# A change to a kernel

A Trainium2 kernel in raw Bass. Each change is traced through the code before it is run; then its result is given, and at the end why.

## The inputs

From the reference program:

~~~python
D_MODEL = 1024
BATCH = 1
SEQ = 256
DEPTH = 1
HEAD_DIM = 64
N_HEADS_NA = 8
N_HEADS_DIL = 8
D_NA = N_HEADS_NA * HEAD_DIM
D_DIL = N_HEADS_DIL * HEAD_DIM
D_MIX = D_NA + D_DIL
GRID_W = 64
NA_ROWS_MAX = 8
NA_COLS = 16
DIL_CONFIGS = ((128, 1), (512, 4), (2048, 16))
Q_BLOCK = 128
PEER_HEADS = 8
PEER_NKEYS = 128
PEER_N = PEER_NKEYS * PEER_NKEYS
PEER_DKEY = 256
PEER_TOPK = 16
PEER_TOKEN_BLOCK = 128
EPS = 1e-6
DEPTH_2 = 2
D_MIX_2 = D_MODEL
GLA_HEADS = 4
GLA_DK = 64
GLA_DV = 128
GLA_WIDTH = GLA_HEADS * GLA_DV
GLA_KEY_WIDTH = GLA_HEADS * GLA_DK
GLA_GATE_RANK = 16
GLA_GATE_TEMP = 16.0
GLA_CHUNK = 64
MLA_HEADS = 4
MLA_NOPE = 128
MLA_ROPE = 64
MLA_QK = MLA_NOPE + MLA_ROPE
MLA_DV = 128
MLA_WIDTH = MLA_HEADS * MLA_DV
MLA_Q_RANK = 256
MLA_KV_RANK = 128
ROPE_THETA = 10000.0
IN_SPLITS = (GLA_KEY_WIDTH, GLA_KEY_WIDTH, GLA_WIDTH, GLA_GATE_RANK, GLA_WIDTH,
             MLA_Q_RANK, MLA_KV_RANK, MLA_ROPE, MLA_WIDTH)
D_IN = sum(IN_SPLITS)
def setup_inputs(seed=0):
    out = dict(first_inputs(seed))
    for name, value in second_inputs(seed + 1).items():
        if name != "x":
            out[name + "_2"] = value
    return out
def setup_inputs(seed=0):
    import zlib
    import numpy as np
    out = dict(_drawn_inputs(seed))
    spreads = {}
    factors = {'norm1_g': 2.939,
     'out_norm_na_g': 3.858,
     'out_norm_dil_g': 3.702,
     'b_gla_gate_2': 8.0,
     'gla_norm_g_2': 4.926,
     'mla_q_norm_g_2': 8.0,
     'mla_kv_norm_g_2': 8.0,
     'q_head_g_2': 8.0,
     'k_head_g_2': 8.0}
    for name, (base, spread) in spreads.items():
        noise = np.random.default_rng([zlib.crc32(name.encode()), seed]).standard_normal(out[name].shape)
        drawn = base * np.exp(spread * noise) if base else spread * noise
        out[name] = __import__('jax').numpy.asarray(drawn.astype(out[name].dtype))
    for name, factor in factors.items():
        out[name] = (out[name] * factor).astype(out[name].dtype)
    return out
~~~

## The kernel

This version passes the check below. Parts that the changes do not touch are left out, as marked.

~~~python
from contextlib import ExitStack
import numpy as np
import concourse.bass as bass
from concourse import mybir
ALU = mybir.AluOpType
ACT = mybir.ActivationFunctionType
F32 = mybir.dt.float32
BF16 = mybir.dt.bfloat16
U32 = mybir.dt.uint32
I32 = mybir.dt.int32
AX = mybir.AxisListType
P = 128
S = 256
NT = S // P
D = 1024
KD = D // P
# ... lines 17 to 22 left out
RPB_R, RPB_C = 15, 31
PH = 8
NKEY = 128
TOPK = 16
SLOTS = PH * TOPK
GROUP = 8
NG = NT * SLOTS // GROUP
PIECES = NT * PH // 2
GPP = NG // PIECES
# ... lines 32 to 43 left out
for _name, _w in (("ident", 128), ("flip", 128), ("na_window", 512), ("segment", 256), ("same_chunk", 128),
                  ("causal", 384), ("inv_freq", 32), ("iota", 16)):
# ... lines 46 to 48 left out
def shape_constants():
# ... lines 50 to 66 left out
    put("iota", np.broadcast_to(np.arange(16), (P, 16)))
# ... lines 68 to 70 left out
    slopes = 2.0 ** (-(np.arange(8) + 1.0))
    dil = slopes[None, :, None, None] * d[:, None] - logc[:, None]
    dil = np.where(count[:, None] > 0, dil, NEG).astype(np.float32)
    return c, np.ascontiguousarray(dil.reshape(P, -1))
class Banks:
    def __init__(self):
# ... lines 77 to 86 stand in the diff
        self.base = list(self.uses)
    def end_layer(self):
        self.per_layer = [u - b for u, b in zip(self.uses, self.base)]
    def before(self, name, layer):
        bank, n, in_layer = self.jobs[name]
        return bank, (layer * self.per_layer[bank] + n if in_layer else n)
ADA = [2, 3, 0, 1] + list(range(4, 12))
def front_schedule():
# ... lines 95 to 99 left out
    for h in range(NH + 2):
# ... lines 101 to 106 left out
        elif h < 10:
# ... lines 108 to 122 left out
        if h >= NH:
            out.append(("half", 0, h - NH, 0))
    return out + [("half", 1, t, 0) for t in range(NT)]
def router_schedule():
    return [("pq", 0), ("sc", 0, 0), ("pq", 1), ("pq", 2), ("pq", 3)] + [
        ("sc", t, ch) for ch in range(4) for t in range(NT) if (t, ch) != (0, 0)]
def y_schedule():
    out = [("ada", 10), ("oT", 1)]
    for t in range(NT):
        out += [("half", ch, t, 1) for ch in range(2)]
# ... lines 133 to 145 left out
def plan_banks():
# ... lines 147 to 153 left out
    for job in front_schedule():
# ... lines 155 to 158 left out
        elif kind == "block":
            if job[2] % 2 == 0:
                b.plan(("qk", i, job[2] // 2))
        elif kind == "v tile":
            b.plan(("v", i, job[2]))
        elif kind == "PV":
# ... lines 165 to 167 left out
        elif kind == "oT":
            for t in range(NT):
                b.plan(("oT", t, i))
        elif kind == "half":
            b.plan(("y", i, job[2]))
        elif kind in ("nab", "ada", "S", "PT"):
            b.plan(job)
    for job in y_schedule():
        if job[0] == "ada":
            b.plan(job)
# ... lines 178 to 183 stand in the diff
                for t in range(NT):
                    for g in range(2):
                        b.plan(("hT", t, g), None if t == 0 else 6 + g)
                    if t == 0:
                        for j in range(2):
                            b.plan(job + (j,))
                b.plan(("ada", 11))
                b.plan(("skT",))
            else:
                for j in range(2):
                    b.plan(job + (j,))
        else:
# ... lines 196 to 202 stand in the diff
        for g in range(2):
            b.plan(("zT", t, g))
        if t == 0:
            for j in range(2):
                b.plan(("gqk", j))
        b.plan(("c", t))
# ... lines 209 to 234 left out
    for kind, i in mla_schedule():
# ... lines 236 to 239 left out
        elif kind == "cT2":
# ... lines 241 to 251 left out
class Chain:
    def __init__(self, eng, sem):
        self.eng, self.sem, self.n, self.turn = eng, sem, 0, None
    def step(self, ins):
        ins.then_inc(self.sem, 1)
        self.n += 1
    def wait(self):
        self.eng.wait_ge(self.sem, self.n if self.turn is None else self.turn * self.per + self.n)
    def link(self, ins):
        self.step(ins)
        self.wait()
# ... lines 263 to 267 left out
def program(nc, x, c, ada_w, ada_b, norm1_g, w_in, na_rpb, out_norm_na_g, out_norm_dil_g, w_out, norm2_g,
            peer_wq, peer_subkeys, peer_u, peer_v, final_g, positions_2, norm_g_2, w_in_2, w_gla_gate_up_2,
            b_gla_gate_2, gla_norm_g_2, mla_q_norm_g_2, w_uq_2, mla_kv_norm_g_2, w_ukv_2, q_head_g_2,
            k_head_g_2, w_out_2, shape_const, dil_bias_const, out):
    ctx = ExitStack()
    with ctx:
        def sb(name, shape, dt=F32):
            return ctx.enter_context(nc.sbuf_tensor(name, shape, dt))
# ... lines 276 to 282 stand in the diff
        hT = sb("hT", [P, KD, S])
        modb = sb("modb", [P, 6, D])
        gains = sb("gains", [P, 3, D])
        R = sb("R", [P, 16384])
        vec_rows = sb("vec_rows", [24, P])
# ... lines 288 to 295 left out
        ids = sb("ids", [P, NT * SLOTS], U32)
        gates = sb("gates", [P, NT * SLOTS])
# ... lines 298 to 305 left out
        kept = ["ident", "segment", "same_chunk", "causal", "inv_freq", "iota"]
# ... lines 307 to 311 left out
        ident, segment, causal, inv_freq, iota = (where[n] for n in ("ident", "segment", "causal", "inv_freq", "iota"))
# ... lines 313 to 318 left out
        vrow = region(12288, NT, D)
        flip = start[:, 0:P]
        na_window = start[:, P:640].rearrange("p (t s) -> p t s", t=NT)
        na_raw = [hrow[:, :, :].rearrange("p a b -> p (a b)").rearrange("p (h s) -> p h s", h=8), region(14336, 8, S)]
# ... lines 323 to 326 left out
        scores = region(4096, PIECES, 4, NKEY)
        one_piece = region(8192, 4, NKEY)
        cand = region(8704, 2, TOPK * TOPK)
        hit = region(9216, 4, TOPK, TOPK)
        top_v = region(10240, 2, 2, TOPK)
        top_i = region(10304, 2, 2, TOPK, dt=U32)
        best_v = region(10368, 2, TOPK)
        best_j = region(10400, 2, TOPK, dt=U32)
        best_ab = region(10432, 2, 2, TOPK, dt=U32)
        picked = region(10496, 2, 2, TOPK)
        shifted = region(10560, 2, TOPK)
        ytmp = region(14336, 2, 512)
        urow = wring[:, 0:2, :].rearrange("p a (b d) -> p (a b) d", d=D)
        vgat = wring[:, 2:4, :].rearrange("p a (b d) -> p (a b) d", d=D)
        diag = hT[:, :, :].rearrange("p a b -> p (a b)").rearrange("p (s m) -> p s m", m=P)
        zeros = pT[:, 0, 0:P]
        ones = gates[:, 0:P]
# ... lines 344 to 394 left out
        a8 = small[:, 112:128].rearrange("p (b s) -> p b s", b=2)
# ... lines 396 to 401 left out
        gsum = small[:, 208:224]
# ... lines 403 to 405 left out
        bank_free = [sem(f"bank_free{i}") for i in range(8)]
# ... lines 407 to 422 left out
        rows_ready = sem("rows_ready")
# ... lines 424 to 426 left out
        x_ready = sem("x_ready")
        softmax_shift = sem("softmax_shift")
        gate_exp = sem("gate_exp")
        ids_ready = sem("ids_ready")
        u_landed = [sem(f"u_landed{i}") for i in range(GROUP)]
        v_landed = [sem(f"v_landed{i}") for i in range(GROUP)]
        u_free = sem("u_free")
# ... lines 434 to 445 left out
        def claim(pe, job, l=None):
            b, n = banks.before(job, l)
            if l is not None or n > 0:
                pe.wait_ge(bank_free[b], n)
            return bank[b]
        def full(ins, job):
            ins.then_inc(bank_full[banks.jobs[job][0]], 1)
        def await_full(eng, job, l=None):
            b, n = banks.before(job, l)
            eng.wait_ge(bank_full[b], n + 1)
            return bank[b]
        def free(ins, job):
            ins.then_inc(bank_free[banks.jobs[job][0]], 1)
        def drained(eng, job, l=None):
            b, n = banks.before(job, l)
            eng.wait_ge(bank_free[b], n + 1)
        def wait_alone(eng):
            eng.sem_inc(waits_passed, 1)
# ... lines 464 to 468 left out
        for job in ([("ada", i) for i in range(4)]
                    + [("qk", 0, 1), ("qk", 1, 1), ("ada", 4), ("v", 2, 1), ("qk", 3, 1), ("ada", 5), ("ada", 6),
                       ("qk", 4, 1), ("ada", 7), ("v", 5, 1), ("ada", 8), ("ada", 9), ("y", 0, 1), ("y", 1, 1),
                       ("pq", 0, 1), ("ada", 10), ("ada", 11), ("pq", 1, 1), ("pq", 2, 1), ("pq", 3, 1)]):
# ... lines 473 to 484 left out
        def landed2(eng, n, l):
            s = n % 4
            per = 16 * (DMAS2[s] + DMAS2[s + 4])
            here = 16 * sum(DMAS2[j] for j in range(s, n + 1, 4))
            eng.wait_ge(w_landed[s], l * per + 16 * W1_USES + here)
# ... lines 490 to 493 left out
        def _(sp):
            for n, (w, a, _) in enumerate(W1):
# ... lines 496 to 501 left out
                src, k = chunk_dram(w, 0, a, a + 512), 0
                if n < 4:
                    k = KD // 2
                    sp.dma_start(slot512(n)[:, 0:k, :], src[:, 0:k, :]).then_inc(first_half_landed[n], 16)
                sp.dma_start(slot512(n)[:, k:, :], src[:, k:, :]).then_inc(w_landed[n % 4], 16)
# ... lines 507 to 520 left out
            sp.wait_ge(u_free, NG * GROUP)
            sp.wait_ge(v_free, NG * GROUP - 6)
            for n in range(4):
                if n == 2:
                    sp.wait_ge(v_free, NG * GROUP)
# ... lines 526 to 536 left out
            sp.wait_ge(x_ready, NT * (3 + LAYERS))
            sp.dma_start(out[0].rearrange("(t p) d -> p t d", p=P), xrow[:, :, :]).then_inc(out_done, 16)
            sp.wait_ge(out_done, 16)
        @block.gpsimd
        def _(pool):
# ... lines 542 to 544 left out
            pool.dma_start(modb[0:1, 2:6, :].rearrange("p a b -> p (a b)"), ada_b[:, 2 * D:6 * D]).then_inc(adab_landed, 16)
# ... lines 546 to 550 left out
            for r in range(ROWS):
                pb, qt = 64 * (r % 2), r // 2
                for kr in range(ROWS):
                    src = bass.AP(na_rpb.tensor, (kr - r + 7) * RPB_C - 48, [[1, 64], [RPB_R * RPB_C, 8], [1, 64]])
                    pool.dma_start(na_raw[qt][pb:pb + 64, :, kr * GRID_W:(kr + 1) * GRID_W], src).then_inc(rpb_landed, 16)
# ... lines 556 to 571 left out
            def gather(dst, table, index, landed):
                wait_alone(pool)
                pool.indirect_dma_start(dst, None, table, bass.IndirectOffsetOnAxis(index, 0)).then_inc(landed, 16)
            def u_rows(n, s, first=False):
                if not first:
                    pool.wait_ge(u_free, (n - 1) * GROUP + s + 1)
                i = n * GROUP + s
                gather(urow[:, s, :], peer_u[0], ids[:, i:i + 1], u_landed[s])
            def v_rows(n, s):
                if n > 0:
                    pool.wait_ge(v_free, (n - 1) * GROUP + s + 1)
                elif s % (GROUP // 2) == 0:
                    await_full(pool, ("pq", 2 + s // (GROUP // 2), 1))
                i = n * GROUP + s
                gather(vgat[:, s, :], peer_v[0], ids[:, i:i + 1], v_landed[s])
            def piece(k):
                for n in range(k * GPP, (k + 1) * GPP):
                    ahead = n + 1
                    if ahead < NG and ahead % GPP == 0:
                        pool.wait_ge(ids_ready, ahead // GPP + 1)
                    for s in range(GROUP):
                        if ahead < NG:
                            u_rows(ahead, s)
                        v_rows(n, s)
            def inverse_rms(n, *norms):
# ... lines 597 to 600 left out
                chain.wait()
# ... lines 602 to 604 left out
                chain.wait()
                pool.sem_inc(inv_rms_ready, 1)
# ... lines 607 to 610 left out
            pool.wait_ge(rows_ready, 4 * NT)
            load_gains(0)
            pool.wait_ge(ids_ready, 1)
# ... lines 614 to 634 left out
        def _(act):
# ... lines 636 to 639 left out
            act.dma_start(xrow[:, :, :], x[0].rearrange("(t p) d -> p t d", p=P)).then_inc(x_landed, 16)
            act.dma_start(vec_rows[0:16, :], ada_b[0, 0:2 * D].rearrange("(k p) -> k p", p=P)).then_inc(vec_landed, 16)
# ... lines 642 to 650 left out
            def squares(srcs, cols, junk=junk1):
                for src, i in zip(srcs, cols):
                    w = int(np.prod(src.shape[1:]))
                    chain.link(act.activation(junk[:, 0:w], src, ACT.Square, accum_out=ss[:, i:i + 1]))
                act.sem_inc(squares_ready, 1)
            def rms(srcs, dim, cols, junk=junk1):
                for src, i in zip(srcs, cols):
                    w = int(np.prod(src.shape[1:]))
                    chain.link(act.activation(junk[:, 0:w], src, ACT.Square, accum_out=ss[:, i:i + 1]))
                a, b = cols[0], cols[-1] + 1
                chain.link(act.activation(ss[:, a:b], ss[:, a:b], ACT.Ln, scale=1.0 / dim, bias=eps))
                act.activation(rstd[:, a:b], ss[:, a:b], ACT.Exp, scale=-0.5).then_inc(rstd_ready, 1)
# ... lines 663 to 666 left out
            rms([xrow[:, t, :] for t in range(NT)], D, [0, 1], junk)
            def evac_T(kind, l=None, tiles=range(NT), groups=range(2)):
                for t in tiles:
                    for g in groups:
                        pb = await_full(act, (kind, t, g), l)
                        free(act.activation(hT[:, 4 * g:4 * g + 4, t * P:(t + 1) * P], quad(pb[:, :]), ACT.Copy), (kind, t, g))
            def ada_out(i):
                n = ADA[i]
                pb = await_full(act, ("ada", i))
                free(act.activation(modb[:, n // 2, (n % 2) * 512:(n % 2 + 1) * 512], pb[:, :], ACT.Copy), ("ada", i))
# ... lines 677 to 680 left out
            def evac_qk(n, j):
                pb = await_full(act, ("qk", n, j))
                i = {0: 0, 1: 4, 3: 8, 4: 12}[n] + 2 * j
                free(act.activation(qkT[:, i:i + 2, :].rearrange("p a b -> p (a b)"), pb[:, :], ACT.Copy,
                                    scale=-HD ** -0.5 if n in (0, 3) else 1.0), ("qk", n, j))
            def evac_v(n, t):
                pb = await_full(act, ("v", n, t))
                a = 0 if n == 2 else 512
                free(act.activation(vrow[:, t, a:a + 512], pb[:, :], ACT.Copy), ("v", n, t))
            def norm_heads(g):
                act.wait_ge(heads_ready, g + 1)
                squares([hrow[:, t, g * 512:(g + 1) * 512] for t in range(NT)], [2 * g, 2 * g + 1])
            def evac_oT(g):
                for t in range(NT):
                    pb = await_full(act, ("oT", t, g))
                    free(act.activation(hT[:, 4 * g:4 * g + 4, t * P:(t + 1) * P], quad(pb[:, :]), ACT.Copy), ("oT", t, g))
            for job in front_schedule():
# ... lines 698 to 701 left out
                elif kind == "v":
                    for t in range(NT):
                        evac_v(h, t)
                elif kind == "block" and job[2] % 2 == 1:
                    evac_qk(h, job[2] // 2)
                elif kind == "v tile":
                    evac_v(h, job[2])
                elif kind == "ada":
                    ada_out(h)
                elif kind == "S":
# ... lines 712 to 716 left out
                        act.activation(Em[:, h % 2, qt, :], Tm[:, h % 2, qt, :], ACT.Exp, scale=-1.0,
                                       bias=accmin[:, i:i + 1], accum_out=rsum[:, qt, h:h + 1]).then_inc(exp_ready, 1)
                elif kind == "norm":
                    norm_heads(0)
                elif kind == "oT":
                    evac_oT(0)
# ... lines 723 to 733 stand in the diff
                act.activation(shifted, shifted, ACT.Exp).then_inc(gate_exp, 1)
            def peer_group(n, b, first=False):
                act.wait_ge(u_free, (n + 1) * GROUP)
                act.activation(g8[:, b, :], a8[:, b, :], ACT.Gelu).then_inc(gelu_ready, 1)
                act.wait_ge(weights_ready, n + 1)
                for s in range(GROUP):
                    if not first:
                        act.wait_ge(v_free, (n - 2) * GROUP + s + 1)
                    act.activation(diag[:, b * GROUP + s, :], ident, ACT.Copy, scale=w8[:, b, s:s + 1]).then_inc(diag_ready, 1)
            for job in router_schedule():
                if job[0] == "pq":
                    ch = job[1]
                    for j in range(2):
                        pb = await_full(act, ("pq", ch, j))
                        i = 4 * ch + 2 * j
                        free(act.activation(pqT[:, i:i + 2, :].rearrange("p a b -> p (a b)"), pb[:, :], ACT.Copy), ("pq", ch, j))
                        if (ch, j) == (3, 1):
                            peer_group(0, 0, first=True)
                    if ch == 1:
                        exponentials_of_gates(0)
                else:
# ... lines 755 to 765 stand in the diff
                if t == 0:
                    rms([xrow[:, t, :]], D, [t])
# ... lines 768 to 779 stand in the diff
            evac_T("zT", 0, [0])
            norm_after(1)
            def layer(l, last=False):
                act.wait_ge(x_ready, l * NT + NT * 3)
                squares([xrow[:, 1, :]], [5], junk)
                evac_T("zT", l, [1])
                for t in range(NT):
                    pb = await_full(act, ("c", t), l)
                    chain.link(act.activation(junk[:, 0:QR], pb[:, 0:QR], ACT.Square, accum_out=ss[:, 6 + t:7 + t]))
                    chain.link(act.activation(junk[:, 0:KVR], pb[:, QR:QR + KVR], ACT.Square, accum_out=ss[:, 8 + t:9 + t]))
                    free(act.activation(crow[:, t, :], pb[:, 0:CW], ACT.Copy), ("c", t))
                    if t == 0:
                        for j in range(2):
                            pb = await_full(act, ("gqk", j), l)
                            dst = (gqT, gkT)[j]
                            free(act.activation(dst.rearrange("p a b -> p (a b)"), pb[:, :], ACT.Copy,
                                                scale=GDK ** -0.5 if j == 0 else 1.0), ("gqk", j))
                pb = await_full(act, ("lr",), l)
                free(act.activation(lrT[0:LR, :], pb[0:LR, 0:S], ACT.Copy), ("lr",))
                chain.wait()
                act.sem_inc(squares_ready, 1)
                for t in range(NT):
                    pb = await_full(act, ("cT", t), l)
                    free(act.activation(cqT[:, :, t * P:(t + 1) * P], pb[:, 0:384].rearrange("p (a b) -> p a b", a=3), ACT.Copy),
                         ("cT", t))
                def values(t):
                    pb = await_full(act, ("gv", t), l)
                    free(act.activation(gv[:, t, :], pb[:, :], ACT.Copy), ("gv", t))
# ... lines 808 to 812 left out
                chain.wait()
                gt = gtmp.rearrange("p a b -> p (a b)")
                chain.link(act.activation(gt, gt, ACT.Exp, scale=-1.0))
# ... lines 816 to 825 left out
                for t in range(NT):
                    chain.link(act.activation(junk[:, 0:ROPE], crow[:, t, QR + KVR:CW], ACT.Square,
                                              accum_out=ssh[:, 16 + t:17 + t]))
                    for hp in range(2):
                        pb = await_full(act, ("uq", t, hp), l)
                        for i in range(2):
                            h = 2 * hp + i
                            chain.link(act.activation(junk[:, 0:QK], pb[:, i * QK:(i + 1) * QK], ACT.Square,
                                                      accum_out=ssh[:, 4 * t + h:4 * t + h + 1]))
                        free(act.activation(qrow[:, t, 2 * hp:2 * hp + 2, :].rearrange("p a b -> p (a b)"),
                                            pb[:, 0:2 * QK], ACT.Copy), ("uq", t, hp))
                        pb = await_full(act, ("ukv", t, hp), l)
                        for i in range(2):
                            h = 2 * hp + i
                            chain.link(act.activation(junk[:, 0:NOPE], pb[:, i * 256:i * 256 + NOPE], ACT.Square,
                                                      accum_out=ssh[:, 8 + 4 * t + h:9 + 4 * t + h]))
                        free(act.activation(kvrow[:, t, 2 * hp:2 * hp + 2, :].rearrange("p a b -> p (a b)"),
                                            pb[:, :], ACT.Copy), ("ukv", t, hp))
                    if t == 0:
                        decays()
                    for h in range(MH):
                        i = 8 + 4 * t + h
                        if h == 0:
                            chain.wait()
                        chain.step(act.activation(ssh[:, i:i + 1], ssh[:, i:i + 1], ACT.Identity, bias=ssh[:, 16 + t:17 + t]))
                chain.wait()
                act.sem_inc(squares_ready, 1)
                values(1)
                for kind, dst in (("gg", silu_g), ("mg", silu_m)):
                    for t in range(NT):
                        pb = await_full(act, (kind, t), l)
                        free(act.activation(dst[:, t, :], pb[:, :], ACT.Silu), (kind, t))
                        if kind == "mg" and t == 0:
# ... lines 859 to 864 left out
                            chain.wait()
                            act.sem_inc(squares_ready, 1)
# ... lines 867 to 885 left out
                if not last:
                    act.wait_ge(x_ready, l * NT + NT * 3 + 1)
# ... lines 888 to 895 left out
        def _(pe):
            def transpose_tile(kind, t, rows_before, l=None):
                pe.wait_ge(rows_ready, rows_before + t + 1)
# ... lines 899 to 953 left out
            def neighbourhood_rows(n):
                pe.wait_ge(rpb_landed, 16 * ROWS * ROWS)
                pb = claim(pe, ("nab", n))
                qt, part = n // 4, n % 4
                full(pe.matmul(pb[:, :], flip, na_raw[qt][:, 2 * part:2 * part + 2, :].rearrange("p a b -> p (a b)"),
                               start=True, stop=True), ("nab", n))
            def output_half(ch, t, half):
                if ch == 0:
                    drained(pe, ("oT", t, half))
# ... lines 963 to 1005 left out
            def transpose_heads(g):
                for t in range(NT):
                    pe.wait_ge(rows_ready, NT * (g + 1) + t + 1)
# ... lines 1009 to 1081 left out
            def peer_group(n, b, t):
                pb = [bank[banks.jobs[("peer", t, half)][0]] for half in range(2)]
                for s in range(GROUP):
                    pe.wait_ge(v_landed[s], 16 * (n + 1) if isinstance(n, int) else n * 16 + 16)
                    pe.wait_ge(diag_ready, n * GROUP + s + 1)
                    for half in range(2):
                        last = pe.matmul(pb[half][:, :], diag[:, b * GROUP + s, :], vgat[:, s, half * 512:(half + 1) * 512],
                                         start=False, stop=False, skip_group_check=True)
                    last.then_inc(v_free, 1)
            pe.wait_ge(ids_ready, 1)
# ... lines 1092 to 1103 left out
            with pe.Fori(0, LAYERS) as l:
# ... lines 1105 to 1250 left out
                for t in range(NT):
                    pe.wait_ge(rows_ready, l * (2 * NT) + 5 * NT + t + 1)
# ... lines 1253 to 1260 left out
        def _(dve):
            chain = Chain(dve, dve_step)
            def bc(ap, *shape):
                return ap.to_broadcast([P, *shape])
            chain.step(dve.memset(eps, EPS))
            chain.wait()
            chain.link(dve.memset(ones, 1.0))
            dve.sem_inc(consts_set, 1)
            def sum_ada(i, steps=range(KD)):
# ... lines 1270 to 1272 left out
                for k in steps:
# ... lines 1274 to 1277 left out
                    chain.wait()
                    before = modb[:, n // 2, (n % 2) * 512:(n % 2 + 1) * 512] if k == 0 else acc
                    ins = dve.scalar_tensor_tensor(acc, w[:, k, :], csil[:, k:k + 1], before, ALU.mult, ALU.add)
# ... lines 1281 to 1287 left out
            for t in range(NT):
                dve.tensor_scalar(hrow[:, t, :], xrow[:, t, :], rstd[:, t:t + 1], None, ALU.mult).then_inc(rows_ready, 1)
# ... lines 1290 to 1292 left out
            for i in range(4):
# ... lines 1294 to 1304 left out
                chain.wait()
                dve.sem_inc(ada_summed, 1)
# ... lines 1307 to 1331 left out
            chain.wait()
            for s in range(2):
                chain.step(dve.tensor_scalar(turns[:, :, s, :], ang, 1 / (2 * np.pi), 0.25 * (1 - s), ALU.mult, ALU.add))
            chain.wait()
# ... lines 1336 to 1341 left out
            chain.wait()
# ... lines 1343 to 1347 left out
            def neighbourhood_bias(i):
                qt, part = i // 4, i % 4
# ... lines 1350 to 1352 left out
            def normalize(g):
# ... lines 1354 to 1362 left out
                dve.sem_inc(heads_ready, 1)
            def scale_heads(g):
                dve.wait_ge(inv_rms_ready, 1 + g)
                for t in range(NT):
                    a, i = slice(g * 512, (g + 1) * 512), 2 * g + t
                    dve.scalar_tensor_tensor(hrow[:, t, a], hrow[:, t, a], rstd[:, i:i + 1], gains[:, 2, a],
                                             ALU.mult, ALU.mult).then_inc(rows_ready, 1)
            dve.wait_ge(adab_landed, 16)
            for job in front_schedule():
# ... lines 1372 to 1374 left out
                elif kind == "S":
# ... lines 1376 to 1383 left out
                    for qt in range(NT):
                        i = 2 * (h % 2) + qt
                        ins = dve.tensor_tensor_reduce(Tm[:, h % 2, qt, :], pb[:, qt * S:(qt + 1) * S], bias[:, h, qt, :], 1.0, 3e38,
                                                       ALU.add, ALU.min, accmin[:, i:i + 1])
# ... lines 1388 to 1392 left out
                    chain.wait()
                    dve.sem_inc(masked_ready, 1)
                elif kind == "PT":
# ... lines 1396 to 1402 left out
                elif kind == "O":
                    normalize(h)
                elif kind == "scale":
                    dve.wait_ge(gains_landed, 48)
                    scale_heads(0)
                elif kind == "sum ada":
                    sum_ada(h, range(job[2], job[3]))
            scale_heads(1)
            def add_gated(job, gate, ch, t, i, ready=None):
                pb = await_full(dve, job)
                a = slice(ch * 512, (ch + 1) * 512)
                free(dve.tensor_tensor(ytmp[:, i, :], pb[:, :], modb[:, gate, a], ALU.mult), job)
                drained(dve, job)
                ins = dve.tensor_tensor(xrow[:, t, a], xrow[:, t, a], ytmp[:, i, :], ALU.add)
                if ready is None:
                    chain.link(ins)
                else:
                    ins.then_inc(ready, 1)
# ... lines 1421 to 1423 left out
            def modulated(t):
                dve.wait_ge(x_ready, t + 1)
                dve.wait_ge(inv_rms_ready, 3 + t)
                chain.link(dve.scalar_tensor_tensor(hrow[:, t, :], xrow[:, t, :], rstd[:, t:t + 1], modb[:, 4, :], ALU.mult, ALU.mult))
                dve.tensor_tensor(hrow[:, t, :], hrow[:, t, :], modb[:, 3, :], ALU.add).then_inc(rows_ready, 1)
            for t in range(NT):
                for ch in range(2):
                    add_gated(("y", ch, t), 2, ch, t, t, x_ready if ch == 1 else None)
                modulated(t)
            sum_ada(11)
            pb = await_full(dve, ("skT",))
            free(dve.tensor_copy(skT[:, :, :].rearrange("p a b -> p (a b)"), pb[:, 0:2 * P]), ("skT",))
            def steps_done():
# ... lines 1437 to 1523 stand in the diff
                    dve.wait_ge(rstd_ready, 2)
                else:
                    dve.wait_ge(inv_rms_ready, 5)
                dve.scalar_tensor_tensor(xrow[:, t, :], xrow[:, t, :], rstd[:, t:t + 1], gains[:, 0, :],
                                         ALU.mult, ALU.mult).then_inc(x_ready, 1)
            def layer_norm(l, t, rms_count, x_count):
                dve.wait_ge(gains2_landed, l * 128 + 128)
                if rms_count is None:
                    dve.wait_ge(rstd_ready, 3)
                else:
                    dve.wait_ge(inv_rms_ready, rms_count)
                dve.wait_ge(x_ready, x_count)
# ... lines 1536 to 1555 stand in the diff
                    drained(dve, ("c", t), l)
                dve.wait_ge(inv_rms_ready, l * 5 + 7)
                for t in range(NT):
                    chain.step(dve.scalar_tensor_tensor(crow[:, t, QR:QR + KVR], crow[:, t, QR:QR + KVR], rstd[:, 8 + t:9 + t], g_kv,
                                                        ALU.mult, ALU.mult))
                    chain.wait()
# ... lines 1562 to 1565 left out
                for a in range(2):
                    chain.step(dve.tensor_scalar(log_a[:, a, :], pb[:, a * S:(a + 1) * S], bgate[:, a:a + 1], 0.0, ALU.add, ALU.min))
                chain.wait()
                la = log_a.rearrange("p a b -> p (a b)")
                free(dve.tensor_tensor(la, la, gtmp.rearrange("p a b -> p (a b)"), ALU.subtract), ("gl",))
                drained(dve, ("gl",), l)
                for a in range(2):
                    chain.step(dve.tensor_tensor_scan(bcum[:, a, :], segment, log_a[:, a, :], 0.0, ALU.mult, ALU.add))
                chain.wait()
                dve.sem_inc(dve_to_act, 1)
                b4 = bcum.rearrange("p a (c i) -> p a c i", i=GCH)
                for a in range(2):
                    ins = dve.tensor_tensor(ke[:, a, :].rearrange("p (c i) -> p c i", i=GCH),
                                            bc(b4[:, a, :, GCH - 1:GCH], S // GCH, GCH), b4[:, a, :, :], ALU.subtract)
                    chain.step(ins)
                chain.wait()
                dve.sem_inc(dve_to_act, 1)
# ... lines 1583 to 1589 left out
                chain.wait()
                dve.sem_inc(dve_to_pe, 1)
# ... lines 1592 to 1597 left out
                for t in range(NT):
# ... lines 1599 to 1603 left out
                    chain.step(dve.tensor_tensor(qrow[:, t, :, :], qrow[:, t, :, :], bc(rq.unsqueeze(2), MH, QK), ALU.mult))
                    chain.step(dve.tensor_tensor(kvrow[:, t, :, 0:NOPE], kvrow[:, t, :, 0:NOPE], bc(rk.unsqueeze(2), MH, NOPE), ALU.mult))
                    chain.step(dve.tensor_tensor(kpe[:, t, :], crow[:, t, QR + KVR:CW], g_kh[:, NOPE:QK], ALU.mult))
                    chain.wait()
                    chain.step(dve.tensor_tensor(qrow[:, t, :, :], qrow[:, t, :, :], bc(g_qh.unsqueeze(1), MH, QK), ALU.mult))
                    chain.step(dve.tensor_tensor(kvrow[:, t, :, 0:NOPE], kvrow[:, t, :, 0:NOPE], bc(g_kh[:, 0:NOPE].unsqueeze(1), MH, NOPE), ALU.mult))
# ... lines 1610 to 1615 left out
                    chain.wait()
                    q1, q2 = qrow[:, t, :, NOPE:NOPE + HR], qrow[:, t, :, NOPE + HR:QK]
                    cb, sb_ = bc(cos.unsqueeze(1), MH, HR), bc(sin.unsqueeze(1), MH, HR)
# ... lines 1619 to 1625 left out
                    chain.wait()
# ... lines 1627 to 1629 left out
                    chain.wait()
                    dve.sem_inc(dve_to_pe, 1)
                for odd in range(2):
# ... lines 1633 to 1638 left out
                    dve.sem_inc(dve_to_pe, 1)
# ... lines 1640 to 1643 left out
                for i in (1, 2):
                    pb = await_full(dve, ("U", i), l)
                    for a in range(2):
                        ins = dve.scalar_tensor_tensor(state[:, i, a, :], state[:, i - 1, a, :], e4[:, a, i, GCH - 1:GCH],
# ... lines 1648 to 1653 left out
                    chain.wait()
                dve.sem_inc(dve_to_pe, 1)
# ... lines 1656 to 1668 left out
                chain.wait()
                dve.sem_inc(gains2_used, 1)
                dve.sem_inc(linear_out_ready, 1)
                for kind, h in mla_schedule():
                    if kind == "ms":
# ... lines 1674 to 1687 left out
                        chain.wait()
                        dve.sem_inc(m_masked, 1)
# ... lines 1690 to 1696 left out
                for t in range(NT):
# ... lines 1698 to 1703 left out
                    dve.tensor_tensor(o, o, silu_m[:, t, :], ALU.mult).then_inc(rows_ready, 1)
                for t in range(NT):
# ... lines 1706 to 1710 left out
                    dve.sem_inc(x_ready, 1)
# ... lines 1712 to 1738 left out
~~~

## The check

Each version is built for the chip and then run in the instruction-level simulator with its race detector on. The run must end, and the outputs must be finite and agree with the reference within bounds. A version can fail by a data race, a semaphore race, a deadlock, NaN or inf, wrong values, a read of memory that it has not written, or a refusal by the build. The simulator fills memory that was never written with NaN and refuses most reads of bytes that still belong to an earlier tile.

## Change 1, to the kernel above

~~~diff
--- before.py
+++ after.py
@@ -77,10 +77,11 @@
         self.uses = [0] * 8
         self.jobs = {}
         self.next = 0
+        self.width = 6
         self.base = None
     def plan(self, name, bank=None):
         if bank is None:
-            bank, self.next = self.next, (self.next + 1) % 6
+            bank, self.next = self.next, (self.next + 1) % self.width
         self.jobs[name] = (bank, self.uses[bank], self.base is not None)
         self.uses[bank] += 1
     def start_layer(self):
@@ -178,6 +179,7 @@
         elif job[0] == "oT":
             for t in range(NT):
                 b.plan(("oT", t, job[1]), 6 + t)
+    b.next, b.width = 0, 4
     for job in router_schedule():
         if job[0] == "pq":
             if job[1] == 0:
@@ -196,7 +198,9 @@
             b.plan(job)
     for t in range(NT):
         for half in range(2):
-            b.plan(("peer", t, half), 6 + half if t == 0 else 4 + half)
+            b.plan(("h", t, half), (4 if t == 0 else 0) + half)
+            b.plan(("peer", t, half), (6 if t == 0 else 2) + half)
+    b.width = 6
     b.next = 0
     b.start_layer()
     for t in range(NT):
@@ -276,7 +280,8 @@
         def sem(name):
             return ctx.enter_context(nc.semaphore(name))
         banks = plan_banks()
-        bank = [ctx.enter_context(nc.psum_tensor(f"bank{i}", [P, 512], F32)) for i in range(8)]
+        psum = ctx.enter_context(nc.psum_tensor("bank", [P, 8, 512], F32))
+        bank = [psum[:, i, :] for i in range(8)]
         wring = sb("wring", [P, 4, 4096])
         xrow = sb("xrow", [P, NT, D])
         hrow = sb("hrow", [P, NT, D])
@@ -723,11 +728,17 @@
             norm_heads(1)
             ada_out(10)
             evac_oT(1)
+            def rows_to_psum(t):
+                act.wait_ge(rows_ready, 3 * NT + t + 1)
+                for half in range(2):
+                    pb = claim(act, ("h", t, half))
+                    full(act.activation(pb[:, :], hrow[:, t, half * 512:(half + 1) * 512], ACT.Copy), ("h", t, half))
             for t in range(NT):
                 act.wait_ge(x_ready, t + 1)
                 squares([xrow[:, t, :]], [t])
             evac_T("hT")
             ada_out(11)
+            rows_to_psum(0)
             def exponentials_of_gates(k):
                 act.wait_ge(softmax_shift, k + 1)
                 wait_alone(act)
@@ -755,11 +766,16 @@
                     _, t, g = job
                     pb = await_full(act, job)
                     free(act.activation(scores[:, 4 * t + g, :, :].rearrange("p a b -> p (a b)"), pb[:, :], ACT.Copy), job)
-            def piece(k, first=False, last=False):
+            def piece(k, first=False, last=False, finish=False):
                 for b in range(GPP):
                     if not (first and b == 0):
                         peer_group(k * GPP + b, b % 2, first and b < 2)
-                    if b == (2 if first else 1) and not last:
+                    if finish and b == 1:
+                        norm_after(0)
+                    if finish and b == 2:
+                        act.wait_ge(x_ready, NT + 2)
+                        rms([xrow[:, 0, :]], D, [4])
+                    if b == (1 if first else 0) and not last:
                         exponentials_of_gates(k + 1)
             def norm_after(t):
                 act.wait_ge(x_ready, NT + 2 * t + 1)
@@ -768,12 +784,10 @@
                 else:
                     squares([xrow[:, t, :]], [t])
             piece(0, first=True)
+            rows_to_psum(1)
             with act.Fori(1, PIECES // NT) as k:
                 piece(k)
-            piece(PIECES // NT)
-            norm_after(0)
-            act.wait_ge(x_ready, NT + 2)
-            rms([xrow[:, 0, :]], D, [4])
+            piece(PIECES // NT, finish=True)
             with act.Fori(PIECES // NT + 1, PIECES - 1) as k:
                 piece(k)
             piece(PIECES - 1, last=True)
@@ -1437,87 +1451,114 @@
                 chain.wait()
                 if chain.turn is not None:
                     wait_alone(dve)
-            def top16(units):
+            halves = [(one_piece[:, j, :], top_v[:, j // 2, j % 2, :], top_i[:, j // 2, j % 2, :]) for j in range(4)]
+            pairs = [(cand[:, h, :], best_v[:, h, :], best_j[:, h, :]) for h in range(2)]
+            hit_rows = [P, 4, TOPK, TOPK]
+            def choose(k, part):
                 steps_done()
-                for src, v, i in units:
-                    chain.step(dve.max(v[:, 0:8], src))
-                steps_done()
-                for src, v, i in units:
-                    chain.step(dve.max_index(i[:, 0:8], v[:, 0:8], src))
-                steps_done()
-                for src, v, i in units:
-                    chain.step(dve.match_replace(src, v[:, 0:8], src, -3.0e38))
-                steps_done()
-                for src, v, i in units:
-                    chain.step(dve.max(v[:, 8:16], src))
-                steps_done()
-                for src, v, i in units:
-                    chain.step(dve.max_index(i[:, 8:16], v[:, 8:16], src))
-            def best_halves(k):
-                chain.wait()
-                chain.link(dve.tensor_copy(one_piece.rearrange("p a b -> p (a b)"),
-                                           scores[:, bass.ds(k, 1), :, :].rearrange("p o a b -> p (o a b)")))
-                top16([(one_piece[:, j, :], top_v[:, j // 2, j % 2, :], top_i[:, j // 2, j % 2, :]) for j in range(4)])
-            def best_pairs(k):
-                chain.wait()
-                chain.link(dve.tensor_tensor(cand.rearrange("p h (a b) -> p h a b", a=TOPK),
-                                             bc(top_v[:, :, 0, :].unsqueeze(3), 2, TOPK, TOPK),
-                                             bc(top_v[:, :, 1, :].unsqueeze(2), 2, TOPK, TOPK), ALU.add))
-                top16([(cand[:, h, :], best_v[:, h, :], best_j[:, h, :]) for h in range(2)])
-                chain.wait()
-                chain.step(dve.tensor_tensor(shifted, best_v, bc(best_v[:, :, 0:1], 2, TOPK), ALU.subtract))
-                chain.wait()
-                dve.sem_inc(softmax_shift, 1)
-                chain.step(dve.tensor_scalar(best_ab[:, :, 0, :], best_j, 4, None, ALU.logical_shift_right))
-                chain.step(dve.tensor_scalar(best_ab[:, :, 1, :], best_j, 15, None, ALU.bitwise_and))
-            def experts_and_gates(k):
-                chain.wait()
-                chain.link(dve.tensor_tensor(hit, bc(best_ab.rearrange("p h s k -> p (h s) k").unsqueeze(3), 4, TOPK, TOPK),
-                                             iota.unsqueeze(1).unsqueeze(1).to_broadcast([P, 4, TOPK, TOPK]), ALU.is_equal))
-                chain.link(dve.tensor_tensor(hit, hit, bc(top_i.rearrange("p h s k -> p (h s) k").unsqueeze(2), 4, TOPK, TOPK), ALU.mult))
-                chain.link(dve.tensor_reduce(picked.rearrange("p h s k -> p (h s k)"), hit.rearrange("p h k a -> p (h k) a"), AX.X, ALU.add))
+                units = halves if part < 6 else pairs
                 here = bass.ds(k * 2 * TOPK, 2 * TOPK)
-                chain.link(dve.scalar_tensor_tensor(ids[:, here].rearrange("p (h k) -> p h k", h=2), picked[:, :, 0, :],
-                                                    float(NKEY), picked[:, :, 1, :], ALU.mult, ALU.add))
-                dve.sem_inc(ids_ready, 1)
-                dve.wait_ge(gate_exp, k + 1)
-                wait_alone(dve)
-                chain.link(dve.tensor_reduce(gsum[:, 0:2], shifted, AX.X, ALU.add))
-                chain.link(dve.reciprocal(gsum[:, 8:10], gsum[:, 0:2]))
-                chain.step(dve.tensor_tensor(gates[:, here].rearrange("p (h k) -> p h k", h=2), shifted,
-                                             bc(gsum[:, 8:10].unsqueeze(2), 2, TOPK), ALU.mult))
+                if part == 0:
+                    chain.step(dve.tensor_copy(one_piece.rearrange("p a b -> p (a b)"),
+                                               scores[:, bass.ds(k, 1), :, :].rearrange("p o a b -> p (o a b)")))
+                elif part == 6:
+                    chain.step(dve.tensor_tensor(cand.rearrange("p h (a b) -> p h a b", a=TOPK),
+                                                 bc(top_v[:, :, 0, :].unsqueeze(3), 2, TOPK, TOPK),
+                                                 bc(top_v[:, :, 1, :].unsqueeze(2), 2, TOPK, TOPK), ALU.add))
+                elif part in (1, 7):
+                    for src, v, i in units:
+                        chain.step(dve.max(v[:, 0:8], src))
+                elif part in (2, 8):
+                    for src, v, i in units:
+                        chain.step(dve.max_index(i[:, 0:8], v[:, 0:8], src))
+                elif part in (3, 9):
+                    for src, v, i in units:
+                        chain.step(dve.match_replace(src, v[:, 0:8], src, -3.0e38))
+                elif part in (4, 10):
+                    for src, v, i in units:
+                        chain.step(dve.max(v[:, 8:16], src))
+                elif part in (5, 11):
+                    for src, v, i in units:
+                        chain.step(dve.max_index(i[:, 8:16], v[:, 8:16], src))
+                elif part == 12:
+                    chain.step(dve.tensor_scalar(best_ab[:, :, 0, :], best_j, 4, None, ALU.logical_shift_right))
+                    chain.step(dve.tensor_scalar(best_ab[:, :, 1, :], best_j, 15, None, ALU.bitwise_and))
+                    chain.step(dve.tensor_tensor(shifted, best_v, bc(best_v[:, :, 0:1], 2, TOPK), ALU.subtract))
+                    steps_done()
+                    dve.sem_inc(softmax_shift, 1)
+                elif part == 13:
+                    chain.step(dve.tensor_tensor(hit, bc(best_ab.rearrange("p h s k -> p (h s) k").unsqueeze(3), 4, TOPK, TOPK),
+                                                 iota.unsqueeze(1).unsqueeze(1).to_broadcast(hit_rows), ALU.is_equal))
+                elif part == 14:
+                    chain.step(dve.tensor_tensor(hit, hit, bc(top_i.rearrange("p h s k -> p (h s) k").unsqueeze(2), 4, TOPK, TOPK),
+                                                 ALU.mult))
+                elif part == 15:
+                    chain.step(dve.tensor_reduce(picked.rearrange("p h s k -> p (h s k)"), hit.rearrange("p h k a -> p (h k) a"),
+                                                 AX.X, ALU.add))
+                elif part == 16:
+                    chain.step(dve.scalar_tensor_tensor(ids[:, here].rearrange("p (h k) -> p h k", h=2), picked[:, :, 0, :],
+                                                        float(NKEY), picked[:, :, 1, :], ALU.mult, ALU.add))
+                    steps_done()
+                    dve.sem_inc(ids_ready, 1)
+                else:
+                    dve.wait_ge(gate_exp, k + 1)
+                    wait_alone(dve)
+                    chain.link(dve.tensor_reduce(gsum[:, 0:2], shifted, AX.X, ALU.add))
+                    chain.link(dve.reciprocal(gsum[:, 8:10], gsum[:, 0:2]))
+                    chain.step(dve.tensor_tensor(gates[:, here].rearrange("p (h k) -> p h k", h=2), shifted,
+                                                 bc(gsum[:, 8:10].unsqueeze(2), 2, TOPK), ALU.mult))
             chain.step(dve.memset(aT.rearrange("p a b c -> p (a b c)"), 0.0))
             chain.link(dve.memset(zeros, 0.0))
             await_full(dve, ("ada", 11))
             drained(dve, ("sc", 0, 0))
-            best_halves(0)
-            best_pairs(0)
-            experts_and_gates(0)
+            for part in range(18):
+                choose(0, part)
             chain.wait()
-            def peer_group(n, b, t):
-                for s in range(GROUP):
-                    dve.wait_ge(u_landed[s], n * 16 + 16)
-                    dve.tensor_tensor_reduce(urow[:, s, :], urow[:, s, :], hrow[:, t, :], 1.0, 0.0, ALU.mult, ALU.add,
-                                             a8[:, b, s:s + 1]).then_inc(u_free, 1)
+            def h_psum(t):
+                b0 = banks.jobs[("h", t, 0)][0]
+                return psum[:, b0:b0 + 2, :].rearrange("p a b -> p (a b)")
+            def await_rows(t):
+                for part in range(2):
+                    await_full(dve, ("h", t, part))
+            def release_rows(t):
+                for part in range(2):
+                    dve.sem_inc(bank_free[banks.jobs[("h", t, part)][0]], 1)
+            def product(n, b, s, t):
+                dve.wait_ge(u_landed[s], n * 16 + 16)
+                dve.tensor_tensor_reduce(urow[:, s, :], urow[:, s, :], h_psum(t), 1.0, 0.0, ALU.mult, ALU.add,
+                                         a8[:, b, s:s + 1]).then_inc(u_free, 1)
+            def weights(n, b):
                 dve.wait_ge(gelu_ready, n + 1)
                 dve.tensor_tensor(w8[:, b, :], g8[:, b, :], gates[:, bass.ds(n * GROUP, GROUP)], ALU.mult).then_inc(weights_ready, 1)
             dve.wait_ge(rows_ready, 4 * NT)
-            def piece(k, t, next_piece, first=False):
-                steps = {0: [best_halves], 1: [best_pairs], 2: [experts_and_gates]}
-                if first:
-                    steps = {1: [best_halves], 2: [best_pairs, experts_and_gates]}
+            def piece(k, t, next_piece, first=False, finish=None):
                 for b in range(GPP):
-                    peer_group(k * GPP + b, b % 2, t)
-                    for step in steps.get(b, []) if next_piece else []:
-                        for job in router_schedule():
-                            if job[0] == "sc" and step is best_halves:
-                                drained(dve, job)
-                        step(k + 1)
+                    n = k * GPP + b
+                    for s in range(GROUP):
+                        product(n, b % 2, s, t)
+                        if s == (0 if first and b == 1 else 1) and not (first and b == 0):
+                            weights(n - 1, (b + 1) % 2)
+                        if next_piece:
+                            i = b * GROUP + s - (GROUP if first else 0)
+                            if i == 0:
+                                for job in router_schedule():
+                                    if job[0] == "sc":
+                                        drained(dve, job)
+                            if 0 <= i < 16:
+                                choose(k + 1, i)
+                            if i == (15 if first else 16):
+                                choose(k + 1, 16)
+                            elif i == 20:
+                                choose(k + 1, 17)
+                        if finish is not None and s in (5, 7):
+                            finish(b, s)
                 if next_piece:
                     chain.wait()
-            def after_peer(t):
-                for part in range(2):
-                    add_gated(("peer", t, part), 5, part, t, part, x_ready if part == 1 else None)
+                else:
+                    weights(n, b % 2)
+            def add_experts(t, part):
+                add_gated(("peer", t, part), 5, part, t, part, x_ready if part == 1 else None)
+            def final_norm(t):
                 dve.wait_ge(fing_landed, 16)
                 dve.wait_ge(x_ready, NT + 2 * t + 1)
                 if t == 0:
@@ -1536,20 +1577,31 @@
                 dve.scalar_tensor_tensor(hrow[:, t, :], xrow[:, t, :], rstd[:, 4 + t:5 + t], g_in, ALU.mult, ALU.mult)\
                     .then_inc(rows_ready, 1)
             half = PIECES // NT
+            await_rows(0)
             piece(0, 0, True, first=True)
             with dve.Fori(1, half) as k:
                 chain.loop(k - 1, 42)
                 piece(k, 0, True)
                 chain.end_loop(half - 1)
-            piece(half, 1, True)
-            after_peer(0)
-            layer_norm(0, 0, None, NT + 2)
+            release_rows(0)
+            await_rows(1)
+            def finish_tile_0(b, s):
+                if b == 1:
+                    add_experts(0, 0 if s == 5 else 1)
+                elif b == 2 and s == 7:
+                    final_norm(0)
+                elif b == 3 and s == 7:
+                    layer_norm(0, 0, None, NT + 2)
+            piece(half, 1, True, finish=finish_tile_0)
             with dve.Fori(half + 1, PIECES - 1) as k:
                 chain.loop(k - (half + 1), 42)
                 piece(k, 1, True)
                 chain.end_loop(half - 2)
             piece(PIECES - 1, NT - 1, False)
-            after_peer(1)
+            release_rows(1)
+            for part in range(2):
+                add_experts(1, part)
+            final_norm(1)
             def layer(l, last=False):
                 layer_norm(l, 1, l * 5 + 6, l * NT + 3 * NT)
                 for t in range(NT):
~~~

### Trace

**Step 1. Inventory.**
- `Banks`: adds `width`, 6 by default.
- `plan_banks`: `next, width = 0, 4` before the router. New jobs ("h",t,half) use banks 4,5 for t=0 and 0,1 for t=1. Peer jobs move to 6,7 and 2,3. Width returns to 6 before the layer.
- PSUM: one tensor [P,8,512]; `bank[i]` becomes a slice.
- ACT: `rows_to_psum`; `exponentials_of_gates` one group earlier; tile-0 norms inside `piece(4, finish=True)`.
- DVE: router work cut into 18 parts; products read `h_psum`; `weights` lags one group; tile-0 finish sits inside piece 4; `release_rows`/`await_rows` are added.

**Step 2. Router banks.** PIECES=8, GPP=4, NG=32. With width 4: hT(0,0),(0,1) take banks 0,1; pq(0,0),(0,1) take 2,3; hT(1,g) takes 6,7; ada 11 takes 0 and skT 1. Then sc(0,0) takes 2; pq1 takes 3,0; pq2 takes 1,2; pq3 takes 3,0; the seven remaining sc jobs take 1,2,3,0,1,2,3. Can a claim wait for a later free? pq(2,0) needs skT freed, which DVE does before `choose`. pq3 needs pq1, which ACT frees before `peer_group(0)`. The sc jobs after pq3 are needed only later. No cycle appears.

**Step 3. Copying h.** `act.wait_ge(rows_ready, 3 * NT + t + 1)` asks for 7 and 8. Increments before `modulated` total 2+2+2=6, so tiles 0 and 1 give exactly 7 and 8. The claim of 4,5 follows all y jobs, freed by DVE, and earlier ada jobs freed by ACT. Tile 1 claims 0,1 after `piece(0)`, when ACT has evacuated every sc job. The data is fp32, and ACT may write fp32 to PSUM. Each activation covers 512 columns, one bank.

**Step 4. The product operand.** `h_psum(t)` is [P,1024] over two adjacent banks, contiguous. The instruction has one SBUF tensor and one PSUM tensor. The Trainium skill's PSUM page allows one PSUM tensor input on VectorE; its errata page allows several banks in one read. PE accumulates tile 0 in 6,7 while DVE reads 4,5, and tile 1 in 2,3 while DVE reads 0,1. ACT's write to 0,1 occurs while PE uses 6,7. No shared bank.

**Step 5. Does the release precede completion of the reads?** `dve.sem_inc(bank_free[...], 1)` stands alone, and products increment `u_free`, not the chain. After tile 0, group 15's last product may still run when `release_rows(0)` fires. Bank 4's next writer is c(0); bank 5's is zT(1,0). Both follow zT(0), whose transpose waits for rows made by `layer_norm(0)`. DVE reaches that only after `weights(15)` waited for gelu 16, and ACT's gelu waited `u_free` 128. So the reads are finished by a semaphore path. For tile 1, `weights(31)` before `release_rows(1)` waits gelu 32, hence `u_free` 256. Banks 0,1 are safe too. Each h job is freed once, matching its planned use.

**Step 6. Lagging weights, start.** ACT `peer_group(0)` needs `weights_ready` 1 before evacuating the remaining sc jobs. DVE issues `weights(0)` at b=1, s=0, after product(1,0). Pool issues u(1,0) before v(0,0), and u(1,0) needs only `u_free` 1. Then `weights(0)` comes before the `drained` loop over sc jobs. ACT proceeds, and DVE passes the drains. v(0,4) needs pq(3,1) full, already true for ACT to be there.

**Step 7. Lagging weights, middle.** Group n needs products (n,0),(n,1) before `weights(n-1)`. Pool reaches u(n,1) past v(n-1,0), which needs `v_free` for (n-2,0). That needs `weights(n-2)`, issued in group n-1. The dependency runs backwards. At n=16, ids for piece 4 were published in piece 3, b=2, s=0. Parity `(b + 1) % 2` gives 1 at b=0, matching group n-1's b=3.
Buffers: product n reuses a8 after `weights(n-2)` waited its gelu. ACT reuses g8 after `weights_ready` n-1. w8 is rewritten only after gelu n, behind diag n-2 on ACT's FIFO. At the end, `weights(n, b % 2)` supplies group 31.

**Step 8. The 18 parts.** Steps: 1 + 5·4 = 21; 1 + 5·2 = 11, giving 32; part 12 adds 3, giving 35; parts 13–16 add 4, giving 39; part 17 adds 3, giving 42, equal to `chain.loop(..., 42)`. Every part opens with `steps_done()`, so copy, max, index, replace, shift and comparison each see completed inputs. Part 12 waits again before `softmax_shift`.
In the first piece, i=0 is b=1,s=0; i=15 is b=2,s=7 and also runs part 16; i=20 is b=3,s=4. Otherwise part 16 is at b=2,s=0 and part 17 at b=2,s=4. None is skipped or repeated.

**Step 9. Gate exponential.** Normally ACT waits for the shift after peer group b=0; DVE supplies it at b=1,s=4, after `weights` for b=0 at s=1. DVE waits for `gate_exp` at b=2,s=4. In the first piece ACT waits after group 1, DVE signals at b=2,s=4 and reads at b=3,s=4. These meet without a cycle. Group 4k's gates are read in the next piece, after `chain.wait()`.

**Step 10. Tile-0 finish.** At b=1,s=5 DVE needs peer(0) full. Group 15's weights were issued at b=0,s=1, so PE can finish. Part 1 raises `x_ready` to 3. ACT, after group 17 (weights at b=2,s=1), computes rstd 2. DVE uses it at b=2,s=7 and makes `x_ready` 4. ACT, after group 18 (weights at b=3,s=1), makes rstd 3, and DVE uses it at b=3,s=7. All precede their waits. Could Pool be stuck if gains come after its piece 4? Product (19,7) is already issued and v(19,7) needs only group 18, so it can finish.
`layer_norm` overwrites hrow tile 0; products no longer read it, and the ACT copy was awaited by `await_rows(0)`. Where `junk1` and the gains loads lie is left out. That matters because the norm now overlaps the selection regions, but nothing printed shows an overlap.

**Step 11. Later counts and accumulation.** `start_layer` records uses including h and peer, so layer claims count both. The peer opening matmuls are left out; `peer_group` looks up its moved banks by job. gqk in 2,3 waits for peer(1) to be freed by `add_experts`. The single PSUM tensor is 16 KiB per partition, exactly the memory, and its slices keep the old [P,512] shape.

**Step 12. Weighing.** No certain fault follows. The riskiest access is the PSUM row read around `release_rows`; `dve.wait_ge(gelu_ready, n + 1)` closes it through ACT's `u_free` wait. Remaining doubt lies in the unseen scratch placement and the loop-time waits. The forecast is a pass.

Verdict before the run: it passes the check (chance of passing: 77 in 100).

### Result

The version passed the check. It also gave the right result on a Trainium2 chip.

## Why change 1 passed

A near version deadlocked:

~~~text
DeadlockException: Deadlock detected!
simulate(): machine quiescent with 33 timeline(s) still parked — deadlock:
  core 0 I-101: parked on SemWait { wait: SyncWait { sync_type: semaphore, id: 173, ant_name: Some("u_free"), wait_mode: sem_ge_imm, wait_value: Some(256), wait_reg: None }, receive_overhead_ns: 0 }
  core 0 I-3074: parked on SemWait { wait: SyncWait { sync_type: semaphore, id: 175, ant_name: Some("weights_ready"), wait_mode: sem_ge_imm, wait_value: Some(1), wait_reg: None }, receive_overhead_ns: 8 }
[cut]
~~~

From that version to this one (the hunks that bear on the fault; 5 others are left out):

~~~diff
--- before.py
+++ after.py
@@ -1530,10 +1532,10 @@
                 dve.tensor_tensor(w8[:, b, :], g8[:, b, :], gates[:, bass.ds(n * GROUP, GROUP)], ALU.mult).then_inc(weights_ready, 1)
             dve.wait_ge(rows_ready, 4 * NT)
-            def piece(k, t, next_piece, first=False):
+            def piece(k, t, next_piece, first=False, finish=None):
                 for b in range(GPP):
                     n = k * GPP + b
                     for s in range(GROUP):
                         product(n, b % 2, s, t)
-                        if s == 1 and not (first and b == 0):
+                        if s == (0 if first and b == 1 else 1) and not (first and b == 0):
                             weights(n - 1, (b + 1) % 2)
                         if next_piece:
~~~

The tightest place is the first piece's second group. On ACT, evacuating `pq` (3,1) leads straight into `peer_group(0, 0, first=True)`, which holds at `act.wait_ge(weights_ready, n + 1)` with value 1. ACT evacuates the seven remaining `sc` jobs only after that. On DVE, i == 0 falls at b = 1, s = 0, and `drained(dve, job)` there waits for those same jobs.

`if s == (0 if first and b == 1 else 1)` issues `weights(0)` after product (1,0) and ahead of the drain loop. ACT passes, frees the `sc` banks, and DVE passes.

The near version has `if s == 1`, so DVE reaches the drain loop at s = 0 with `weights(0)` still unissued. ACT waits for DVE and DVE waits for ACT. The message shows I-3074 parked on `weights_ready` at 1, which fits. The park on `u_free` at 256 is likely SP's `sp.wait_ge(u_free, NG * GROUP)`, a consequence. DVE's own park is in the cut part. The rule comes from the code: a queue's waits block its later instructions. The other differing lines move tile 0's finish into piece 4, after this point. The near version with only the `s` condition changed was not run.

The trace in hindsight. The forecast was right. One detail of step 1 is false, without effect on the forecast: the peer jobs of tile 0 already stood in banks 6,7, and only those of tile 1 move, from 4,5 to 2,3. Step 6 decided it: it places `weights(0)` "at b=1, s=0" and "before the `drained` loop", exactly the order that the near version lacks. Step 12 ranks the `release_rows` reads as riskiest, while the near run fails at step 6's place.

Recounted: 42 chain steps, banks 2 and 3,0 and 1,2 and 3,0 for the router, rows counts 7 and 8, `x_ready` 3 and 4.

Steps 3 (earlier `y` and `ada` claims), 10 (`junk1`, gains loads, Pool's order) and 11 (opening peer matmuls) rested partly on left-out lines. The simulator pass settles these for its checks, and the chip's right result shows no harm there.

To carry over. When work is interleaved finer and a result is produced one group late, check in the peeled first trip that the producer is issued before any wait whose release sits behind that result on the other engine's queue.
